# A change to a kernel

A Trainium2 kernel in raw Bass. Each change is traced through the code before it is run; then its result is given, and at the end why.

## The inputs

From the reference program:

~~~python
D_MODEL = 1024
BATCH = 1
SEQ = 512
DEPTH = 2
GRID_W = 64
CTX_LEN = 256
EPS = 1e-6
POOL_WINDOWS = (2, 4, 8, 16)
POOL_GROUPS = len(POOL_WINDOWS)
POOL_GROUP_DIM = D_MODEL // 8
POOL_WIDTH = POOL_GROUPS * POOL_GROUP_DIM
SGU_HEADS = 4
SGU_HEAD_DIM = D_MODEL // 8
SGU_WIDTH = SGU_HEADS * SGU_HEAD_DIM
CHUNK = 128
AB_IN = 2 * POOL_WIDTH + 3 * SGU_WIDTH
AB_MIX = POOL_WIDTH + SGU_WIDTH
FNET_HEADS = 4
FNET_HEAD_DIM = D_MODEL // 8
FNET_WIDTH = FNET_HEADS * FNET_HEAD_DIM
MLA_HEADS = 8
QK_NOPE = 64
QK_ROPE = 32
V_DIM = 64
Q_LORA = D_MODEL // 4
KV_LORA = D_MODEL // 8
MLA_WIDTH = MLA_HEADS * V_DIM
CD_IN = 2 * FNET_WIDTH + Q_LORA + KV_LORA + QK_ROPE + MLA_WIDTH
CD_MIX = FNET_WIDTH + MLA_WIDTH
ROPE_AXIS = QK_ROPE // 2
ROPE_BASE = 10000.0
Q_BLOCK = 128
ALPHA = (2 * DEPTH) ** 0.25
BETA = (8 * DEPTH) ** -0.25
N_EVEN = (DEPTH + 1) // 2
N_ODD = DEPTH // 2
CHUNK_2 = 64
HEAD_DIM = 64
N_HEADS_TOTAL = D_MODEL // HEAD_DIM
N_HEADS_B = N_HEADS_TOTAL // 4
def setup_inputs(seed=0):
    out = dict(first_inputs(seed))
    for name, value in second_inputs(seed + 1).items():
        if name != "x":
            out[name + "_2"] = value
    return out
def setup_inputs(seed=0):
    import zlib
    import numpy as np
    out = dict(_drawn_inputs(seed))
    spreads = {}
    factors = {'ctx': 8.0,
     'c_ctx': 5.279,
     'ab_b_mod': 8.0,
     'ab_pool_scale': 8.0,
     'ab_sgu_b': 8.0,
     'cd_b_mod': 8.0,
     'cd_q_norm': 8.0,
     'cd_kv_norm': 8.0,
     'cd_w_q_up': 6.632,
     'diff_lambda_k1_2': 8.0,
     'rel_bias_2': 2.681}
    for name, (base, spread) in spreads.items():
        noise = np.random.default_rng([zlib.crc32(name.encode()), seed]).standard_normal(out[name].shape)
        drawn = base * np.exp(spread * noise) if base else spread * noise
        out[name] = __import__('jax').numpy.asarray(drawn.astype(out[name].dtype))
    for name, factor in factors.items():
        out[name] = (out[name] * factor).astype(out[name].dtype)
    return out
~~~

## The kernel

This version passes the check below. Parts that the changes do not touch are left out, as marked.

~~~python
from contextlib import ExitStack
import math
import numpy as np
import concourse.bass as bass
from concourse import mybir
F32 = mybir.dt.float32
F32R = mybir.dt.float32r
ACT = mybir.ActivationFunctionType
ALU = mybir.AluOpType
AX = mybir.AxisListType
P = 128
D = 1024
KT = D // P
L = 512
LC = 256
LA = L + LC
NT = L // P
NC = LC // P
BANK = 512
# ... lines 20 to 23 left out
HALO = 8
FF = 2816
FT = FF // P
# ... lines 27 to 30 left out
CW = 256
RANGES = ((0, L), (L, LC))
HALVES = ((0, L // 2), (L // 2, L // 2))
# ... lines 34 to 41 left out
MIX_CHUNKS = [(("A", 0), ((0, P), (384, P))), (("C", 0), ((1920, P), (2304, P))), (("V", 0), ((768, 256),)),
              (("A", 1), ((P, P), (512, P))), (("B", 0), ((1152, P), (1408, P))), (("V", 1), ((1024, P), (2688, P))),
              (("C", 1), ((2048, P), (2432, P))), (("V", 2), ((2816, 256),)), (("V", 3), ((1664, 256),)),
              (("C", 2), ((2176, P), (2560, P))), (("B", 1), ((1280, P), (1536, P))), (("A", 2), ((256, P), (640, P)))]
ROPE_AT, ZERO_AT = (2, 0, 3, 1), (None, 1, 2, 0)
# ... lines 47 to 52 stand in the diff
AB_STEPS = [("turn", 5), ("made", 0, 0, 0), ("made", 0, 1, 0), ("mod", 8), ("v", 6, 4), ("v", 6, 5), ("end", 6), ("split", 7),
            ("group", 0, 0, 1), ("group", 0, 1, 1), ("end", 0), ("split", 1), ("sgu_w",), ("mod", 9)]
# ... lines 55 to 74 left out
    def mark(self, event):
        self.count += self.step
        self.values[event] = self.count
        return self.sem, self.step
# ... lines 79 to 87 left out
class Ring:
    def __init__(self, slots):
        self.slots, self.at = list(slots), 0
    def take(self):
        self.at += 1
        return self.slots[(self.at - 1) % len(self.slots)]
# ... lines 94 to 114 left out
    for layer in range(DEPTH):
# ... lines 116 to 157 left out
MIX_ENGINES = {"chunk": "pe", "project": "pe", "project_v": "pe", "keep": "act", "keep_v": "act", "projected": "pe", "out": "pe", "out_end": "act dve pool", "widen": "pe",
# ... lines 159 to 174 left out
    at = {letter: iter([step for step in steps if engine in MIX_ENGINES[step[0]].split()]) for letter, steps in mix_streams().items()}
    order = [next(at[letter]) for letter in MIX_LETTERS[engine]]
    assert all(next(rest, None) is None for rest in at.values())
    return order
PLAN, CHUNK = weight_plan()
# ... lines 180 to 183 left out
def build(nc, A, out):
    ctx = ExitStack()
    names = [0]
    def sb(scope, name, shape, dt=F32):
        names[0] += 1
        return scope.enter_context(nc.sbuf_tensor(f"{name}_{names[0]}", shape, dt))
    with ctx:
        signals = []
        def signal(name, step=1):
            signals.append(Signal(ctx.enter_context(nc.semaphore(name)), step))
            return signals[-1]
        vecs_landed, ident_landed = signal("vectors_landed", 16), signal("ident_landed", 16)
        x_landed, ctx_landed = [signal(f"x_landed_{i}", 16) for i in range(NT)], signal("ctx_landed", 16)
        raw_landed = [signal(f"raw_landed_{i}", 16) for i in range(2)]
# ... lines 198 to 207 left out
        psum_full = signal("psum_full")
        w_hi_made, silu_c_made, mod_row_made = signal("w_hi_made"), signal("silu_c_made"), signal("mod_row_made")
# ... lines 210 to 215 left out
        silu_made, ff_hi_made, mix_kept = signal("silu_made"), signal("ff_hi_made"), signal("mix_kept")
# ... lines 217 to 221 left out
        cols_made, mod_made, w_lo_made = signal("cols_made"), signal("mod_made"), signal("w_lo_made")
        scale_made, part_made, h_lo_made = signal("one_plus_scale_made"), signal("scaled_by_dve"), signal("h_lo_made")
        sgu_w_turned, diag_made, v_stats = signal("sgu_w_turned"), signal("gate_diag_made"), signal("v_stats_made")
        v_normed, u_gated_made, mixed = signal("v_normed"), signal("u_gated_made"), signal("mixed")
        biased, residual, kept_dve = signal("variance_biased"), signal("residual_step"), signal("latent_kept_by_dve")
# ... lines 227 to 232 stand in the diff
        consts_set, zeroed, pooled = signal("consts_set"), signal("pool_in_zeroed"), signal("pooled")
        rsqrt_made, ln_made, masked, stick_cut = (signal(n) for n in ("rsqrt_made", "ln_made", "band_masked", "stick_masked"))
        bank_of, freed = {}, {}
        psum = ctx.enter_context(nc.psum_tensor("psum", [P, 8 * BANK], F32))
        def bank(b, n=BANK, off=0):
            return psum[:, b * BANK + off:b * BANK + off + n]
        def full(event, n=BANK, off=0):
            return bank(bank_of.get(event, 0), n, off)
        def rows(event, p0, p1, n=BANK, off=0):
# ... lines 242 to 259 stand in the diff
        vec_rows = sb(vec_scope, "vec_rows", [NVEC, P])
        vec_scope.close()
        ctx_parts = ExitStack()
        ctx_hi, ctx_lo = sb(ctx_parts, "ctx_hi", [P, KT, LC], F32R), sb(ctx_parts, "ctx_lo", [P, KT, LC], F32R)
# ... lines 264 to 268 left out
        wide = [sb(ctx, "wide", [P, D]) for _ in range(2)]
        post_g, pre_g = sb(ctx, "post_g", [P, D]), sb(ctx, "pre_g", [P, D])
        first = ExitStack()
# ... lines 272 to 331 left out
        cd.close()
        cd_tail = ExitStack()
        cd_g, cd_b = sb(cd_tail, "g_row", [P, D]), sb(cd_tail, "b_row", [P, D])
# ... lines 335 to 340 stand in the diff
        ffn_scope.close()
        mix, mix_tail = ExitStack(), ExitStack()
# ... lines 343 to 381 left out
            return row.rearrange("p (m r) -> p r m", r=2)
        def tokens(h, k, off, n):
# ... lines 384 to 389 stand in the diff
        slot_of, slot_before, last_in, turns = {}, {}, {}, 0
        for key, c in CHUNK.items():
# ... lines 392 to 397 left out
        def weights(key):
            nk, n = shape_of(CHUNK[key])
# ... lines 400 to 438 left out
        def work_free(event):
# ... lines 440 to 452 left out
                return rope_step[was]
            return h_lo_made[was]
# ... lines 455 to 461 stand in the diff
            def raws_to(end):
                while loaded[0] < min(end + 1, len(PLAN)):
                    c = loaded[0]
                    name, layer, kind, c0, n, _ = PLAN[c]
                    nk, width = shape_of(c)
                    if kind == "rows":
                        src = A[name][layer][c0:c0 + 2 * P, :]
                    elif kind == "pieces":
                        src = A[name][layer][:, c0[-1][0]:c0[-1][0] + c0[-1][1]]
                    else:
                        src = A[name][layer][:, c0:c0 + n]
                    dst = raw[c % 2][:, 0:nk * width].rearrange("p (k n) -> p k n", k=nk)
                    if c > 1:
                        before = key_of[c - 2]
                        if before[0] == "mod":
                            sp.wait_ge(*psum_full["modp", before[1]])
                        else:
                            sp.wait_ge(*w_lo_made[before])
                    if kind == "pieces" and len(c0) == 2:
                        first_piece = A[name][layer][:, c0[0][0]:c0[0][0] + P]
                        sp.dma_start(dst[:, :, 0:P], first_piece.rearrange("(k p) n -> p k n", p=P)).then_inc(*raw_landed[c % 2].mark(("first", c)))
                        dst = dst[:, :, P:CW]
# ... lines 484 to 487 left out
            for name, k in VECS:
                src = A[name]
                while len(src.shape) > 1:
                    src = src.rearrange("a b -> (a b)") if len(src.shape) == 2 else src.rearrange("a b c -> (a b c)")
# ... lines 492 to 500 left out
            def late(m):
                s = m % 3 if m < 12 else 0
                before = m - 1 if m > 12 else m - 3
# ... lines 504 to 606 left out
        def tensor_program(pe):
            holder = {}
            rot = Ring(range(8))
            def claim(b, event):
                if b in holder:
                    pe.wait_ge(*freed.get(holder[b], (psum_full.sem, 1)))
                holder[b] = event
                bank_of[event] = b
                return b
            def done(m, event):
                m.then_inc(*psum_full.mark(event))
            def mm(o, lhsT, rhs, start, stop):
                return pe.matmul(o, lhsT, rhs, start=start, stop=stop, skip_group_check=True)
            def mm3(o, st_hi, st_lo, mv_hi, mv_lo, start, stop):
                mm(o, st_hi, mv_hi, start, False)
                mm(o, st_hi, mv_lo, False, False)
                return mm(o, st_lo, mv_hi, False, stop)
# ... lines 624 to 626 left out
            def end(key):
                psum_full.values["used", key] = psum_full.count
# ... lines 629 to 687 left out
            def down(s, nk, hi, lo, ready, follow):
                chunks = nk // 2
                last = [chunks - TAIL + c for c in range(TAIL)]
                for c in range(chunks - TAIL):
                    begin((s, c))
                    for i in range(NT):
                        m = down_part(s, nk, hi, lo, c, i, i * P, ready, c == 0)
                    done(m, ("chunk", s, c))
                    end((s, c))
                for i in range(NT):
                    order = last if i or chunks == TAIL else [last[0], last[2], last[3], last[1]]
                    for n, c in enumerate(order):
                        if i == 0:
                            pe.wait_ge(*w_lo_made[s, c])
                        m = down_part(s, nk, hi, lo, c, i, i * P, ready, chunks == TAIL and n == 0)
                        if s == "cd" and i == n == 0:
                            attn_turns()
                        if n == TAIL - 1:
                            done(m, ("y", s, i))
                        elif i == NT - 1:
                            done(m, ("tail", s, c))
                        if i == NT - 1:
                            end((s, c))
                    if i and follow:
                        follow(i - 1)
                rot.at = 0
# ... lines 714 to 1038 left out
            def cd_ready(i, k, h):
                if k < 4:
                    if i == 0 and h == 0:
                        pe.wait_ge(*h_lo_made["fnet", k])
                elif k == 4 and h == 0:
                    pe.wait_ge(*h_lo_made["attn", i])
            down("cd", KT, h_hi, h_lo, cd_ready, lambda i: rms_turn("cd", i))
            def first_groups(s, groups, to):
                for half_ in range(2):
                    pe.wait_ge(*h_lo_made["rt", s, 2 * half_ + 1, 1])
                    for n, (event, key, j) in enumerate(groups):
                        w = begin(key) if half_ == 0 and j == 0 else weights(key)
                        project((*event, half_), w, j * P, P, h_hi, h_lo, *HALVES[half_], rot)
                        if half_ == 0 and n == 2:
                            rms_turn(s, 3)
                        if half_ == 1 and n == 1:
                            end(groups[0][1])
                end(groups[3][1])
            def ffn(f, layer, before, more):
# ... lines 1058 to 1069 stand in the diff
                down(s, FT, *ff, ready, (lambda i: rms_turn(s, i)) if more else None)
            def mixing(layer, before):
                s = ("mix", layer)
# ... lines 1073 to 1087 left out
                def out_ready(i, k, h):
                    if h == 0 and k in (0, 3):
                        pe.wait_ge(*h_lo_made["ot", s, i, k // 3])
# ... lines 1091 to 1232 left out
        def scalar_program(act):
# ... lines 1234 to 1253 left out
            def split_at(c):
                if c < len(PLAN) and PLAN[c][5]:
                    split_hi(key_of[c])
# ... lines 1257 to 1303 left out
            def turn_square(s, t):
                act.wait_ge(*(ln_put[t] if s == "cd" else residual["x", s, t]))
                if t:
                    act.wait_ge(*psum_full["rt", s, t - 1, 1])
                act.activation(wide[1][:, :], X[:, t, :], ACT.Square, scale=D ** -0.5,
                               accum_out=stat("turn", t, 0, 1)).then_inc(*squared.mark(("turn", s, t)))
            def turn_hi(s, t):
                for h in range(2):
                    event = ("rt", s, t, h)
                    act.wait_ge(*psum_full[event])
                    act.activation(main_hi[:, 4 * h:4 * h + 4, t * P:(t + 1) * P], full(event).rearrange("p (k n) -> p k n", k=4),
                                   ACT.Copy).then_inc(*h_hi_made.mark(event))
            def residual_square(s, t):
                event = ("y", s, t)
                if t:
                    act.wait_ge(*residual["x", s, t - 1])
# ... lines 1320 to 1331 stand in the diff
                    if i == NT - 1 and s != "cd":
                        split_at(first_chunk + chunks)
                        split_at(first_chunk + chunks + 1)
                    if s != "cd":
                        sink(i)
                    if more and i:
                        turn_hi(s, i - 1)
                    if s == "cd" and i == NT - 2:
                        split_at(first_chunk + chunks)
                    if more and i < NT - 1:
                        turn_square(s, i)
                    if s == "cd" and i == NT - 2:
                        split_at(first_chunk + chunks + 1)
# ... lines 1345 to 1518 left out
            def first_groups(before, sinks, split_after):
                for half_ in range(2):
                    for n, sink in enumerate(sinks):
                        sink(half_)
                        if half_ == 0 and n == 0:
                            turn_square(before, 3)
                        if half_ == 0 and n == 1:
                            turn_hi(before, 3)
                        if half_ == 1 and n == 1:
                            split_at(split_after)
            def ffn(f, layer, before, more):
                s = ("ffn", f, layer)
                used = []
                def gate(k, half_, n):
# ... lines 1533 to 1560 stand in the diff
                    dst, scale = feature[c0]
                    event = ("feature", s, c0, half_)
                    copy(dst[:, off:off + n], event, full(event, n), mix_kept, (s, c0), scale=scale)
                sinks = [lambda half_, c0=c0: put(c0, half_, *HALVES[half_]) for c in range(2) for c0, _ in MIX_CHUNKS[c][1]]
# ... lines 1565 to 1668 left out
        def vector_program(dve):
# ... lines 1670 to 1676 left out
            def split_at(c):
                if c < len(PLAN) and PLAN[c][5]:
                    split_lo(key_of[c])
# ... lines 1680 to 1693 left out
            dve.tensor_tensor(mod_sum[:, :], ident[:, 0:2], ident[:, 32:34], ALU.add).then_inc(*mod_sum_made.mark("first"))
# ... lines 1695 to 1742 left out
                    dve.tensor_tensor(w[:, :], y[:, sl], grow[:, sl], ALU.mult).then_inc(*residual.mark(("gated", s, t, h)))
# ... lines 1744 to 1775 left out
            def turn_lo(s, t):
                for h in range(2):
                    event = ("rt", s, t, h)
                    ks, at = slice(4 * h, 4 * h + 4), slice(t * P, (t + 1) * P)
                    split_lo_of(event, main_lo[:, ks, at], full(event).rearrange("p (k n) -> p k n", k=4), main_hi[:, ks, at])
                    freed[event] = h_lo_made[event]
            def residual_add(s, t):
                event, y, w = ("y", s, t), psum[:, 2 * t * BANK:(2 * t + 2) * BANK], wide[0]
                if t == 0:
                    dve.wait_ge(*post_g_landed[s])
                dve.wait_ge(*rsqrt_made[event])
                dve.scalar_tensor_tensor(out=w[:, :], in0=y, scalar=stat("rms", t, 2, 3), in1=post_g[:, :], op0=ALU.mult,
                                         op1=ALU.mult).then_inc(*residual.mark(("normed", s, t)))
                for h in range(2):
# ... lines 1790 to 1801 stand in the diff
                    if s == "cd":
                        sink(i)
                    if more and i:
                        turn_lo(s, i - 1)
                    if s != "cd":
                        sink(i)
                    elif i == NT - 2:
                        split_at(first_chunk + chunks)
                    if more and i < NT - 1:
                        turn_scale(s, i)
                    if i == NT - 2:
                        if s != "cd":
                            split_at(first_chunk + chunks)
                        split_at(first_chunk + chunks + 1)
            def features(p):
# ... lines 1817 to 1819 left out
                dve.tensor_scalar(scale1[:, 2 * p:2 * p + 2, :], mod_ab[:, 8 + 2 * p:10 + 2 * p, :], 1.0, None, ALU.add).then_inc(*scale_made.mark(("ab", p)))
# ... lines 1821 to 1837 left out
            def v_norms(t):
                heads = [4 * t + hd for hd in range(4)]
                places = [full(("v", 6 + hd // 2, t), P, hd % 2 * P + v_place(6 + hd // 2, t)) for hd in range(4)]
# ... lines 1841 to 2054 left out
            for n in range(len(seq) + 2):
# ... lines 2056 to 2066 left out
                if 0 <= n - 1 < len(seq):
# ... lines 2068 to 2072 left out
                    dve.tensor_copy(probsT[(n - 1) % 2][:, BANK:LA], full(event, LA - BANK)).then_inc(*turned_dve.mark(("mla", hd, t)))
# ... lines 2074 to 2087 left out
            for t in range(NT):
# ... lines 2089 to 2092 left out
                dve.tensor_tensor(wv, full(event).rearrange("p (k n) -> p k n", k=4), silu_dg[:, :, t * P:(t + 1) * P],
                                  ALU.mult).then_inc(*part_made.mark(event))
# ... lines 2095 to 2101 stand in the diff
                        if half_ == 0 and n == 1:
                            turn_scale(before, 3)
# ... lines 2104 to 2109 stand in the diff
                def up(k, half_, off, n):
                    event, w = ("up", s, k, half_), work[len(used) % 3][:, 0:n]
# ... lines 2112 to 2130 stand in the diff
                first_groups(before, [lambda half_: None] * 4, CHUNK["mix_in", layer, 2])
                def lambda_sums():
                    dve.wait_ge(*lam_landed[layer])
                    for i in range(2):
                        dve.tensor_tensor(lam[:, 2 * i, :], lam[:, 2 * i, :], lam[:, 2 * i + 1, :], ALU.mult).then_inc(*lam_made.mark((s, i)))
                        dve.wait_ge(*lam_made[s, i])
                        dve.tensor_reduce(lam_s[:, i:i + 1], lam[:, 2 * i, :], AX.X, ALU.add).then_inc(*lam_made.mark(("sums", s)))
                def minus_lambda():
                    dve.wait_ge(*lam_exp[s])
                    dve.tensor_tensor(lam_s[:, 4:5], lam_s[:, 2:3], lam_s[:, 3:4], ALU.subtract).then_inc(*lam_made.mark(("difference", s)))
                    dve.wait_ge(*lam_made["difference", s])
                    dve.tensor_scalar(lam_s[:, 5:6], lam_s[:, 4:5], -1.0, -lam_init, ALU.mult, ALU.add).then_inc(*lam_made.mark(s))
# ... lines 2143 to 2265 left out
                        dve.tensor_tensor(ov, ov, sub_g[:, :].unsqueeze(1).broadcast_to([P, 4, 64]), ALU.mult).then_inc(*ob_step.mark(("done", s, t)))
# ... lines 2267 to 2282 left out
        def gpsimd_program(pool):
# ... lines 2284 to 2293 left out
            for g, window in enumerate(POOL_WINDOWS):
# ... lines 2295 to 2299 left out
                while span < window:
# ... lines 2301 to 2304 left out
                    src, side, span = dst, 1 - side, 2 * span
# ... lines 2306 to 2333 left out
            def mean_rsqrt(event, kind, t, weight=1.0):
                pool.wait_ge(*squared[event])
                pool.tensor_scalar(stat(kind, t, 1, 2), stat(kind, t, 0, 1), 1.0 / weight ** 2, EPS / weight ** 2, ALU.mult,
                                   ALU.add).then_inc(*pool_biased.mark(event))
                pool.wait_ge(*pool_biased[event])
                pool.tensor_tensor(stat(kind, t, 2, 3), stat(kind, t, 1, 2), half[:, 0:1], ALU.pow).then_inc(*rsqrt_made.mark(event))
# ... lines 2340 to 2343 left out
            for layer in range(DEPTH):
                for s in (("ffn", 1, layer), ("mix", layer), ("ffn", 2, layer)):
                    before = {"mix": ("ffn", 1, layer)}.get(s[0])
# ... lines 2347 to 2352 stand in the diff
                        for step in MIX_ORDER["pool"]:
                            if step[0] == "stick_mask":
# ... lines 2355 to 2359 left out
                                for kt in range(NT):
                                    o = STARTS[kt]
                                    pool.tensor_tensor(soft[:, o:o + P], soft[:, o:o + P], strict[:, 0, :], ALU.mult)
                                    pool.tensor_tensor(z[:, o:o + P], z[:, o:o + P], strict[:, 1, :], ALU.add).then_inc(*stick_cut.mark((s, h)))
# ... lines 2364 to 2380 left out
        block = ctx.enter_context(nc.Block())
# ... lines 2382 to 2422 left out
def kernel(**inputs):
# ... lines 2424 to 2433 left out
    A = {n: nc.dram_tensor(f"in_{n}", a.shape, mybir.dt.from_np(a.dtype), kind="ExternalInput").ap()
# ... lines 2435 to 2439 left out
~~~

## The check

Each version is built for the chip and then run in the instruction-level simulator with its race detector on. The run must end, and the outputs must be finite and agree with the reference within bounds. A version can fail by a data race, a semaphore race, a deadlock, NaN or inf, wrong values, a read of memory that it has not written, or a refusal by the build. The simulator fills memory that was never written with NaN and refuses most reads of bytes that still belong to an earlier tile. The race detector takes semaphore waits and drains, with what follows from them, as order. Queue order serves between TensorE's matmuls and transposes, except in the row-tile case below; on another engine it does not order a compute instruction's write after an earlier compute instruction's read, whatever the distance. It also counts as data races, when nothing orders them, two engines on one PSUM bank and 32-partition quadrant, reads included; two matmuls from different row tiles of one tiling mode into one bank and quadrant; and two Pool instructions in which different Q7 cores both read or both write the same 16 partitions, the cores being counted from each operand's start partition. A wait on an engine's compute instruction covers its earlier compute instructions. Most reads of SBUF or PSUM bytes last written under another tensor's name are refused, padding included.

## Change 1, to the kernel above

~~~diff
--- before.py
+++ after.py
@@ -47,6 +47,9 @@
 CD_PIECES = {n: divmod(i, 4) for i, n in enumerate((4, 6, 7, 8, 10, 12, 14, 15, 21, 22, 23, 24, 26, 27, 28, 30))}
 LATE_MOD = [("ab_w_mod", c0) for c0 in range(2 * D, 3 * D, CW)] + [("cd_w_mod", c0) for c0 in range(0, 3 * D, CW)]
 TAIL = 4
+FAST_FROM = 2
+FAST_ORDER = ((1, "A11", "a"), (6, "S2", "b"), (5, "S1", "c"), (7, "S3", "b"), (2, "A12", "a"), (3, "S4", "c"), (4, "A22", "b"))
+FAST_PLACE = {"A11": 0, "A12": 1, "A22": 2, "S1": 3, "S2": 4, "S3": 5, "S4": 6}
 STARTS = {0: 0, 1: 512, 3: 896, 2: 1024}
 SW = 1280
 MOD_FIRST = (0, 4, 1, 5, 2, 6, 3, 7)
@@ -227,6 +230,8 @@
         rope_step, maxed, turned_dve = signal("rope_step"), signal("row_max_made"), signal("probs_turned_by_dve")
         summed, gated, ff_lo_made = signal("reciprocal_made"), signal("up_gated"), signal("ff_lo_made")
         stick_dve = signal("stick_step_dve")
+        fast_rounded = signal("fast_tokens_rounded")
+        fast_summed, fast_kept, fast_mixed, fast_t = signal("fast_summed"), signal("fast_product_kept"), signal("fast_weights_mixed"), signal("fast_tokens_mixed")
         attn_put, lam_made, weighed = signal("attention_put"), signal("lambda_made"), signal("maps_weighed")
         biased_in, ob_step = signal("scores_biased"), signal("subln_step")
         pool_biased = signal("mean_biased_by_pool")
@@ -242,18 +247,27 @@
             b = bank_of.get(event, 0)
             return psum[p0:p1, b * BANK + off:b * BANK + off + n]
         raw = [sb(ctx, "raw", [P, 2048]) for _ in range(2)]
+        plain_scope = ExitStack()
+        w_plain = [[sb(plain_scope, "w_plain", [P, 2048]) for _ in range(2)][1] for _ in range(2)]
+        plain_scope.close()
         w_split = [(sb(ctx, "w_hi", [P, 2048], F32R), sb(ctx, "w_lo", [P, 2048], F32R)) for _ in range(2)]
         X = sb(ctx, "X", [P, NT, D])
         probs_scope = ExitStack()
         sb(probs_scope, "first_blocks", [P, 4, L])
         probs = [sb(probs_scope, "probs", [P, LA]) for _ in range(2)]
         probs_scope.close()
+        plain_scope = ExitStack()
+        main_plain = [sb(plain_scope, "h_plain", [P, KT, L]) for _ in range(2)][1]
+        plain_scope.close()
         main_hi = sb(ctx, "h_hi", [P, KT, L], F32R)
         main_lo = sb(ctx, "h_lo", [P, KT, L], F32R)
         cols = sb(ctx, "cols", [P, NVEC])
         ident = sb(ctx, "ident", [P, P])
         ones = sb(ctx, "ones", [P, P])
         half = sb(ctx, "minus_half", [P, 8])
+        rounded_scope = ExitStack()
+        work_rounded = [sb(rounded_scope, "work_rounded", [P, BANK], F32R) for _ in range(2)]
+        rounded_scope.close()
         work = [sb(ctx, "work", [P, BANK]) for _ in range(3)]
         stats = sb(ctx, "stats", [P, 32])
         vec_scope = ExitStack()
@@ -335,6 +349,9 @@
         cd_spare = [(sb(cd_tail, "spare_hi", [P, 2048], F32R), sb(cd_tail, "spare_lo", [P, 2048], F32R)) for _ in range(2)]
         cd_tail.close()
         first.close()
+        plain_scope = ExitStack()
+        hi_plain, ff_plain = (sb(plain_scope, n, [P, FT, L]) for n in ("ff_room", "ff_plain"))
+        plain_scope.close()
         ffn_scope = ExitStack()
         ff_hi = sb(ffn_scope, "ff_hi", [P, FT, L], F32R)
         ff_lo = sb(ffn_scope, "ff_lo", [P, FT, L], F32R)
@@ -384,6 +401,33 @@
             return h[0][:, k, off:off + n] if off < L else h[1][:, k, off - L:off - L + n]
         h_hi, h_lo = (main_hi, ctx_hi), (main_lo, ctx_lo)
         ff = ((ff_hi, None), (ff_lo, None))
+        quarter = CW
+        t_hi, t_lo, t_plain = [t[:, 8 * i:8 * i + 8, :].rearrange("p a b -> p (a b)").rearrange("p (t k n) -> p t k n", t=4, k=4)
+                               for t, i in ((ff_hi, 0), (ff_hi, 1), (hi_plain, 1))]
+        fast_room, fast_room_plain = [t[:, 16:22, :].rearrange("p a b -> p (a b)") for t in (ff_hi, hi_plain)]
+        def fast_weights(key, name):
+            n = FAST_PLACE[name]
+            if n < 4:
+                parts = [t[:, n * L:(n + 1) * L] for t in (*w_split[slot_of[key]], w_plain[slot_of[key]])]
+            elif key[0] == "gate":
+                parts = [t[:, (n - 4 + 3 * lo) * L:(n - 3 + 3 * lo) * L] for t, lo in ((fast_room, 0), (fast_room, 1), (fast_room_plain, 1))]
+            elif n < 6:
+                return [t[:, 0:4, quarter + (n - 4) * P:quarter + (n - 3) * P] for t in (main_hi, main_lo, main_plain)]
+            else:
+                parts = [t[:, :] for t in (*work_rounded, work[1])]
+            return [t.rearrange("p (k n) -> p k n", k=4) for t in parts]
+        def fast_block(key, k_half, tile):
+            return raw[CHUNK[key] % 2][:, :].rearrange("p (k n) -> p k n", k=KT)[:, 4 * k_half:4 * k_half + 4, tile * P:(tile + 1) * P]
+        def fast_tokens(product, k):
+            if product < 4:
+                k, half_ = {1: (k, 0), 2: (4 + k, 0), 3: (4 + k, 1)}[product]
+                return [t[:, k, half_ * quarter:(half_ + 1) * quarter] for t in (main_hi, main_lo)]
+            return [t[:, {5: 0, 6: 1, 7: 2, 4: 3}[product], k, :] for t in (t_hi, t_lo)]
+        def fast_stage(q, name):
+            i = ("67", "6", "1", "5").index(name)
+            return wide[q % 2][:, i * quarter:(i + 1) * quarter]
+        def fast_keys(f, layer):
+            return [(kind, f, layer, c) for c in range(FAST_FROM, FF // CW) for kind in ("gate", "up")]
         def shape_of(c):
             _, _, kind, _, n, _ = PLAN[c]
             return (2, D) if kind == "rows" else (4 if kind == "fnet" else KT, n)
@@ -455,7 +499,7 @@
         def y_bank(s, t):
             return 4 if (s, t) == ("ab_c", 1) else 2 * t
         def ff_ready(s, k):
-            return ff_lo_made["up", s, k, int(k < 2)]
+            return ff_lo_made["ff", s, k // 2]
         key_of = {c: key for key, c in CHUNK.items()}
         def sync_program(sp):
             loaded = [0]
@@ -1058,12 +1102,40 @@
                 s = ("ffn", f, layer)
                 first_groups(before, [(("gate", s, j), ("gate", f, layer, 0), j) for j in range(2)] +
                              [(("up", s, j), ("up", f, layer, 0), j) for j in range(2)], s)
-                for c in range(1, FF // CW):
+                for c in range(1, FAST_FROM):
                     for kind in ("gate", "up"):
                         w = begin((kind, f, layer, c))
                         for j in range(2):
                             project((kind, s, 2 * c + j, 0), w, j * P, P, h_hi, h_lo, 0, L, rot)
                         end((kind, f, layer, c))
+                rot.at = 2
+                for q, key in enumerate(fast_keys(f, layer)):
+                    banks = {}
+                    for product, name, to in FAST_ORDER:
+                        opens = to not in banks
+                        if opens:
+                            banks[to] = claim(rot.take(), ("fast", s, q, to))
+                        if product == 1:
+                            pe.wait_ge(*w_lo_made[key, "A1"])
+                        elif product == 6:
+                            pe.wait_ge(*w_lo_made[key, "S2"])
+                            if q == 0:
+                                pe.wait_ge(*fast_t["lo", s])
+                        elif product == 7:
+                            pe.wait_ge(*fast_kept[s, q, "6"])
+                            pe.wait_ge(*w_lo_made[key, "S3"])
+                        elif product == 2:
+                            pe.wait_ge(*fast_kept[s, q, "1"])
+                        elif product == 3:
+                            pe.wait_ge(*fast_kept[s, q, "5"])
+                            pe.wait_ge(*w_lo_made[key])
+                        elif product == 4:
+                            pe.wait_ge(*fast_kept[s, q, "67"])
+                        w = fast_weights(key, name)
+                        for k in range(4):
+                            m = mm3(bank(banks[to], quarter), w[0][:, k, :], w[1][:, k, :], *fast_tokens(product, k), opens and k == 0, False)
+                        done(m, ("fast", s, q, product))
+                    end(key)
                 def ready(i, k, h):
                     if i == 0 and h == 0:
                         pe.wait_ge(*ff_ready(s, k))
@@ -1320,12 +1392,16 @@
                 act.wait_ge(*psum_full[event])
                 act.activation(wide[0][:, :], psum[:, 2 * t * BANK:(2 * t + 2) * BANK], ACT.Square, scale=D ** -0.5,
                                accum_out=stat("rms", t, 0, 1)).then_inc(*squared.mark(event))
-            def down(s, nk, sink, more=True):
+            def down(s, nk, sink, more=True, split_ff=None):
                 first_chunk, chunks = CHUNK[s, 0], nk // 2
                 for c in range(chunks - TAIL):
                     if c:
                         split_at(first_chunk + c + 1)
+                    if split_ff:
+                        split_ff(c + 2)
                 for n in range(1, TAIL):
+                    if split_ff and n < 3:
+                        split_ff(chunks - 3 + n)
                     if s != "cd":
                         split_at(first_chunk + chunks - TAIL + n)
                 for i in range(NT):
@@ -1533,28 +1609,81 @@
                     event, u = ("gate", s, k, half_), len(used)
                     used.append((k, half_))
                     if u > 2:
-                        act.wait_ge(*ff_lo_made["up", s, *used[u - 3]])
+                        act.wait_ge(*gated["up", s, *used[u - 3]])
                     elif before == "cd":
                         act.wait_ge(*residual[max((e for e in work_order if work_number[e] % 3 == u), key=work_number.get)])
                     copy(work[u % 3][:, 0:n], event, full(event, n), silu_made, func=ACT.Silu)
-                def up(k, half_, off, n):
-                    event = ("up", s, k, half_)
-                    act.wait_ge(*gated[event])
-                    act.activation(ff_hi[:, k, off:off + n], work[used.index((k, half_)) % 3][:, 0:n], ACT.Copy).then_inc(*ff_hi_made.mark(event))
-                sinks = [lambda half_, j=j: gate(j, half_, LC) for j in range(2)]
-                sinks += [lambda half_, j=j: up(j, half_, *HALVES[half_]) for j in range(2)]
+                keys = fast_keys(f, layer)
+                def hi_blocks(key, name):
+                    if name == "A1":
+                        act.wait_ge(*raw_landed[CHUNK[key] % 2][CHUNK[key]])
+                        act.wait_ge(*psum_full["used", slot_before[key]])
+                        dst = w_split[slot_of[key]][0][:, 0:2 * L].rearrange("p (k n) -> p k n", k=KT)
+                        src = raw[CHUNK[key] % 2][:, :].rearrange("p (k n) -> p k n", k=KT)[:, :, 0:P]
+                    else:
+                        dst, src = fast_weights(key, "A22")[0], fast_block(key, 1, 1)
+                    act.activation(dst, src, ACT.Copy).then_inc(*w_hi_made.mark((key, name)))
+                def hi_mixed(key, name):
+                    act.wait_ge(*fast_mixed[key, name])
+                    dst, _, src = fast_weights(key, name)
+                    act.activation(dst, src, ACT.Copy).then_inc(*w_hi_made.mark((key, name)))
+                def keep(q, product, to, name):
+                    act.wait_ge(*psum_full["fast", s, q, product])
+                    b = bank_of.get(("fast", s, q, to), 0)
+                    act.activation(fast_stage(q, name), bank(b, quarter), ACT.Copy).then_inc(*fast_kept.mark((s, q, name)))
+                def ff_rounded(c):
+                    act.wait_ge(*psum_full["fast", s, len(keys) - 1, 7 if c < 3 else 4])
+                    act.wait_ge(*(fast_summed[s, 2 * (c - FAST_FROM) + 1, "end"] if c >= FAST_FROM else gated["up", s, 2 * c + 1, int(c == 0)]))
+                    act.activation(ff_hi[:, 2 * c:2 * c + 2, :], ff_plain[:, 2 * c:2 * c + 2, :], ACT.Copy).then_inc(*ff_hi_made.mark(("ff", s, c)))
+                sinks = [lambda half_, j=j: gate(j, half_, LC) for j in range(2)] + [lambda half_: None] * 2
                 first_groups(before, sinks, CHUNK["gate", f, layer, 1])
-                for c in range(1, FF // CW):
+                for c in range(1, FAST_FROM):
                     split_at(CHUNK["up", f, layer, c])
                     for j in range(2):
                         gate(2 * c + j, 0, L)
-                    split_at(CHUNK["up", f, layer, c] + 1)
-                    for j in range(2):
-                        up(2 * c + j, 0, 0, L)
+                act.wait_ge(*fast_t["mixed", s])
+                for i in range(4):
+                    act.activation(t_hi[:, i, :, :], t_plain[:, i, :, :], ACT.Copy).then_inc(*fast_rounded.mark((s, i)))
+                for name in ("A1", "A22"):
+                    hi_blocks(keys[0], name)
+                for name in ("S1", "S2", "S3", "S4"):
+                    hi_mixed(keys[0], name)
+                for q, key in enumerate(keys):
+                    following = keys[q + 1] if q + 1 < len(keys) else None
+                    k = 2 * key[3]
+                    if following:
+                        hi_blocks(following, "A1")
+                    else:
+                        split_at(CHUNK[s, 0])
+                    if q > 1:
+                        act.wait_ge(*fast_summed[s, q - 2, "end"])
+                    keep(q, 1, "a", "1")
+                    if following:
+                        hi_blocks(following, "A22")
+                    keep(q, 6, "b", "6")
+                    if key[0] == "up":
+                        act.wait_ge(*fast_summed[s, q - 1, "end"])
+                        rest = ff_plain[:, k:k + 2, :].rearrange("p a b -> p (a b)")[:, quarter:]
+                        act.activation(rest, rest, ACT.Silu).then_inc(*silu_made.mark(("fast", s, q - 1, "rest")))
+                    keep(q, 5, "c", "5")
+                    if following:
+                        hi_mixed(following, "S1")
+                        hi_mixed(following, "S2")
+                    keep(q, 7, "b", "67")
+                    if following:
+                        hi_mixed(following, "S3")
+                        hi_mixed(following, "S4")
+                    if key[0] == "gate":
+                        act.wait_ge(*psum_full["fast", s, q, 2])
+                        act.activation(ff_plain[:, k, 0:quarter], full(("fast", s, q, "a"), quarter), ACT.Silu).then_inc(
+                            *silu_made.mark(("fast", s, q, "first")))
+                        freed["fast", s, q, "a"] = silu_made["fast", s, q, "first"]
+                ff_rounded(0)
+                ff_rounded(1)
                 split_at(CHUNK[s, 1])
                 if f == 1:
                     act.preload_act_table_set("natural_log_exp_and_others")
-                down(s, FT, lambda i: residual_square(s, i), more)
+                down(s, FT, lambda i: residual_square(s, i), more, ff_rounded)
             def mixing(layer, before):
                 s = ("mix", layer)
                 def put(c0, half_, off, n):
@@ -1790,12 +1919,16 @@
                     freed["y", s, t, h] = residual["normed", s, t]
                 dve.wait_ge(*residual["normed", s, t])
                 dve.tensor_tensor(X[:, t, :], X[:, t, :], w[:, :], ALU.add).then_inc(*residual.mark(("x", s, t)))
-            def down(s, nk, sink, more=True):
+            def down(s, nk, sink, more=True, split_ff=None):
                 first_chunk, chunks = CHUNK[s, 0], nk // 2
                 for c in range(chunks - TAIL):
                     if c:
                         split_at(first_chunk + c + 1)
+                    if split_ff:
+                        split_ff(c + 2)
                 for n in range(1, TAIL):
+                    if split_ff and n < 3:
+                        split_ff(chunks - 3 + n)
                     if s != "cd":
                         split_at(first_chunk + chunks - TAIL + n)
                 for i in range(NT):
@@ -2095,7 +2228,7 @@
                 freed[event] = part_made[event]
                 split_lo_of(event, main_lo[:, 4:8, t * P:(t + 1) * P], wv, main_hi[:, 4:8, t * P:(t + 1) * P])
             down("cd", KT, lambda i: layer_norm("cd", i, X[:, i, :], gate_rows[:, 0, :], cd_g))
-            def first_groups(before, sinks, split_after):
+            def first_groups(before, sinks, split_after, then=None):
                 for half_ in range(2):
                     for n, sink in enumerate(sinks):
                         sink(half_)
@@ -2104,6 +2237,8 @@
                             turn_lo(before, 3)
                         if half_ == 1 and n == 1:
                             split_at(split_after)
+                            if then:
+                                then()
             def ffn(f, layer, before, more):
                 s = ("ffn", f, layer)
                 used = []
@@ -2112,19 +2247,115 @@
                     used.append((k, half_))
                     dve.wait_ge(*silu_made["gate", s, k, half_])
                     dve.wait_ge(*psum_full[event])
-                    dve.tensor_tensor(w, w, full(event, n), ALU.mult).then_inc(*gated.mark(event))
+                    dve.tensor_tensor(ff_plain[:, k, off:off + n], w, full(event, n), ALU.mult).then_inc(*gated.mark(event))
                     freed[event] = gated[event]
-                    dve.wait_ge(*ff_hi_made[event])
-                    dve.tensor_tensor(ff_lo[:, k, off:off + n], w, ff_hi[:, k, off:off + n].bitcast(F32), ALU.subtract).then_inc(*ff_lo_made.mark(event))
+                keys = fast_keys(f, layer)
+                def mix_tokens():
+                    def block(k_half, half_):
+                        return [t[:, 4 * k_half:4 * k_half + 4, half_ * quarter:(half_ + 1) * quarter].bitcast(F32) for t in (main_hi, main_lo)]
+                    t1, t2, t3, t4 = [t_plain[:, i, :, :] for i in range(4)]
+                    b11, b21 = [wide[i][:, :].rearrange("p (k n) -> p k n", k=4) for i in range(2)]
+                    dve.wait_ge(*h_lo_made["rt", before, NT - 1, 1])
+                    for dst, b in ((t1, block(0, 1)), (b11, block(0, 0)), (t3, block(1, 1)), (b21, block(1, 0))):
+                        m = dve.tensor_tensor(dst, b[0], b[1], ALU.add)
+                    m.then_inc(*fast_t.mark(("plain", s)))
+                    dve.wait_ge(*fast_t["plain", s])
+                    dve.tensor_tensor(t3, t3, t1, ALU.subtract).then_inc(*fast_t.mark(("T3", s)))
+                    dve.wait_ge(*fast_t["T3", s])
+                    dve.tensor_tensor(t1, t1, b11, ALU.subtract)
+                    dve.tensor_tensor(t2, t3, b11, ALU.add).then_inc(*fast_t.mark(("T2", s)))
+                    dve.wait_ge(*fast_t["T2", s])
+                    dve.tensor_tensor(t4, b21, t2, ALU.subtract).then_inc(*fast_t.mark(("mixed", s)))
+                def lo_blocks(key, name):
+                    dve.wait_ge(*w_hi_made[key, name])
+                    if name == "A1":
+                        dst, hi = [w_split[slot_of[key]][j][:, 0:2 * L].rearrange("p (k n) -> p k n", k=KT) for j in (1, 0)]
+                        src = raw[CHUNK[key] % 2][:, :].rearrange("p (k n) -> p k n", k=KT)[:, :, 0:P]
+                    else:
+                        hi, dst, _ = fast_weights(key, "A22")
+                        src = fast_block(key, 1, 1)
+                    dve.tensor_tensor(dst, src, hi.bitcast(F32), ALU.subtract).then_inc(*w_lo_made.mark((key, name)))
+                def lo_mixed(key, name):
+                    dve.wait_ge(*w_hi_made[key, name])
+                    if name in ("S1", "S2"):
+                        dve.wait_ge(*fast_mixed[key, "S2" if name == "S1" else "S4"])
+                    hi, lo, plain = fast_weights(key, name)
+                    dve.tensor_tensor(lo, plain, hi.bitcast(F32), ALU.subtract).then_inc(*w_lo_made.mark(key if name == "S4" else (key, name)))
+                def half_sums(q):
+                    dve.wait_ge(*fast_kept[s, q, "5"])
+                    for name in ("6", "5"):
+                        dve.tensor_tensor(fast_stage(q, name), fast_stage(q, name), fast_stage(q, "1"), ALU.add).then_inc(
+                            *fast_summed.mark((s, q, "half", name)))
+                def places(q):
+                    k = 2 * keys[q][3]
+                    if keys[q][0] == "gate":
+                        return ff_plain[:, k, quarter:L], ff_plain[:, k + 1, 0:quarter], ff_plain[:, k + 1, quarter:L]
+                    return fast_stage(q, "6"), fast_stage(q, "1"), fast_stage(q, "5")
+                def first_block(q):
+                    dve.wait_ge(*psum_full["fast", s, q, 3])
+                    dve.wait_ge(*fast_summed[s, q, "half", "5"])
+                    dve.tensor_tensor(places(q)[0], fast_stage(q, "6"), full(("fast", s, q, "c"), quarter), ALU.add).then_inc(*fast_summed.mark((s, q, "12")))
+                    freed["fast", s, q, "c"] = fast_summed[s, q, "12"]
+                def last_blocks(q):
+                    k = 2 * keys[q][3]
+                    gates = keys[q][0] == "gate"
+                    dve.wait_ge(*fast_kept[s, q, "67"])
+                    dve.tensor_tensor(places(q)[2], fast_stage(q, "5"), fast_stage(q, "67"), ALU.add).then_inc(*fast_summed.mark((s, q, "22")))
+                    if not gates:
+                        event = ("fast", s, q, "a")
+                        dve.wait_ge(*silu_made["fast", s, q - 1, "first"])
+                        dve.wait_ge(*psum_full["fast", s, q, 2])
+                        dve.tensor_tensor(ff_plain[:, k, 0:quarter], ff_plain[:, k, 0:quarter], full(event, quarter), ALU.mult).then_inc(
+                            *fast_summed.mark((s, q, "11")))
+                        freed[event] = fast_summed[s, q, "11"]
+                    event = ("fast", s, q, "b")
+                    dve.wait_ge(*psum_full["fast", s, q, 4])
+                    dve.tensor_tensor(places(q)[1], fast_stage(q, "1"), full(event, quarter), ALU.add).then_inc(
+                        *fast_summed.mark((s, q, "end" if gates else "21")))
+                    freed[event] = fast_summed[s, q, "end" if gates else "21"]
+                    if not gates:
+                        rest = ff_plain[:, k:k + 2, :].rearrange("p a b -> p (a b)")[:, quarter:]
+                        dve.wait_ge(*silu_made["fast", s, q - 1, "rest"])
+                        dve.wait_ge(*fast_summed[s, q, "21"])
+                        dve.tensor_tensor(rest, rest, wide[q % 2][:, quarter:], ALU.mult).then_inc(*fast_summed.mark((s, q, "end")))
+                def ff_rest(c):
+                    dve.wait_ge(*ff_hi_made["ff", s, c])
+                    at = slice(2 * c, 2 * c + 2)
+                    dve.tensor_tensor(ff_lo[:, at, :], ff_plain[:, at, :], ff_hi[:, at, :].bitcast(F32), ALU.subtract).then_inc(*ff_lo_made.mark(("ff", s, c)))
                 sinks = [lambda half_: None] * 2 + [lambda half_, j=j: up(j, half_, *HALVES[half_]) for j in range(2)]
-                first_groups(before, sinks, CHUNK["gate", f, layer, 1])
-                for c in range(1, FF // CW):
+                first_groups(before, sinks, CHUNK["gate", f, layer, 1], mix_tokens)
+                for c in range(1, FAST_FROM):
                     split_at(CHUNK["up", f, layer, c])
-                    split_at(CHUNK["up", f, layer, c] + 1)
+                for i in range(4):
+                    dve.wait_ge(*fast_rounded[s, i])
+                    m = dve.tensor_tensor(t_lo[:, i, :, :], t_plain[:, i, :, :], t_hi[:, i, :, :].bitcast(F32), ALU.subtract)
+                m.then_inc(*fast_t.mark(("lo", s)))
+                for name in ("A1", "A22"):
+                    lo_blocks(keys[0], name)
+                for name in ("S1", "S2", "S3", "S4"):
+                    lo_mixed(keys[0], name)
+                for c in range(1, FAST_FROM):
                     for j in range(2):
                         up(2 * c + j, 0, 0, L)
+                for q, key in enumerate(keys):
+                    following = keys[q + 1] if q + 1 < len(keys) else None
+                    if q:
+                        last_blocks(q - 1)
+                    if following:
+                        lo_blocks(following, "A1")
+                        lo_blocks(following, "A22")
+                    else:
+                        split_at(CHUNK[s, 0])
+                    half_sums(q)
+                    if following:
+                        for name in ("S1", "S2", "S3", "S4"):
+                            lo_mixed(following, name)
+                    first_block(q)
+                ff_rest(0)
+                last_blocks(len(keys) - 1)
+                ff_rest(1)
                 split_at(CHUNK[s, 1])
-                down(s, FT, lambda i: residual_add(s, i), more)
+                down(s, FT, lambda i: residual_add(s, i), more, ff_rest)
             def mixing(layer, before):
                 s = ("mix", layer)
                 lam_init = 0.8 - 0.6 * math.exp(-0.3 * layer)
@@ -2347,6 +2578,19 @@
                     if s[0] == "ffn":
                         before = ("mix", layer) if s[1] == 2 else ("cd" if layer == 0 else ("ffn", 2, layer - 1))
                     mean_rsqrt(("turn", before, 3), "turn", 3)
+                    if s[0] == "ffn":
+                        for q, key in enumerate(fast_keys(s[1], layer)):
+                            mixed_ = {name: fast_weights(key, name)[2] for name in ("S1", "S2", "S3", "S4")}
+                            pool.wait_ge(*raw_landed[CHUNK[key] % 2][CHUNK[key]])
+                            pool.wait_ge(*psum_full["used", slot_before[key]])
+                            if q == 0:
+                                pool.wait_ge(*fast_t["mixed", s])
+                            pool.tensor_tensor(mixed_["S1"], fast_block(key, 0, 1), fast_block(key, 1, 1), ALU.add).then_inc(*fast_mixed.mark((key, "S1")))
+                            pool.wait_ge(*fast_mixed[key, "S1"])
+                            pool.tensor_tensor(mixed_["S2"], mixed_["S1"], fast_block(key, 0, 0), ALU.subtract).then_inc(*fast_mixed.mark((key, "S2")))
+                            pool.tensor_tensor(mixed_["S3"], fast_block(key, 0, 0), fast_block(key, 0, 1), ALU.subtract).then_inc(*fast_mixed.mark((key, "S3")))
+                            pool.wait_ge(*fast_mixed[key, "S2"])
+                            pool.tensor_tensor(mixed_["S4"], fast_block(key, 1, 0), mixed_["S2"], ALU.subtract).then_inc(*fast_mixed.mark((key, "S4")))
                     if s[0] == "mix":
                         pool.wait_ge(*band_landed[layer])
                         pool.memset(band_bias[0:64, :, 192:256], NEG).then_inc(*masked.mark(s))
~~~

### Trace

Step 1. The hunks, in order.
- Constants: `FAST_FROM = 2`, a product order and places for seven weight blocks.
- Signals: five new ones, `fast_rounded` to `fast_t`.
- Buffers: F32 aliases `w_plain` (over w_lo), `main_plain` (over main_lo), `hi_plain`/`ff_plain` (over ff_hi/ff_lo), and F32R `work_rounded` (over work[0], work[1]).
- Helpers: `fast_weights`, `fast_block`, `fast_tokens`, `fast_stage`, `fast_keys`.
- `ff_ready`: now one mark per pair of blocks.
- Tensor: chunks 2 to 10 become seven products per key in banks a, b, c.
- Scalar: `split_ff` in `down`, rounding of tokens and weights, `keep` into wide, Silu on ff_plain.
- Vector: `split_ff`, `then`, `up` into ff_plain, token mixing, low parts, sums.
- Pool: S1 to S4 for each fast key.

Step 2. Aliases. Each `w_plain` takes the second of two [P, 2048] buffers, so it lies on w_lo of the same slot. `main_plain` is the second [P, KT, L], on main_lo. `work_rounded` has two BANK tiles just after `half`, where `work` then starts, so `work_rounded[1]` and `work[1]` are the same bytes. `ff_plain` follows a room of ff_hi's size, hence ff_lo's bytes. Nothing grows.

Step 3. Places. A1 fills 8 x 128 = 1024 = 2L columns, so A11 is place 0 and A12 place 1; A22 is place 2, S1 place 3, in total 2048. For a gate, S2, S3, S4 take six L blocks of `ff_hi[16:22]`, three hi and three lo. For an up, S2 and S3 take k 0..3, columns 256 to 511 of main. Do the products still need those tokens? `fast_tokens` reads main at (k, 0), (4+k, 0) and (4+k, 1); block (k, 1) is read by no fast product. Pool's first write there is q = 1, after `fast_t["mixed", s]` and after `psum_full["used", slot_before[key]]`. Closed if slot_before of (up, 2) is (up, 1), the two-slot alternation; its computation is left out.

Step 4. Token mixing. t1 = B12 (as hi+lo), t3 = B22; then T3 = t3 - t1, T1 = t1 - B11, T2 = T3 + B11, T4 = B21 - T2. Each dependent step has a wait on the same engine's mark ("plain", "T3", "T2"). `wide` is its scratch; ACT first writes it by `keep` after `act.wait_ge(*fast_t["mixed", s])`. That overlap is ordered.

Step 5. PSUM, q = 0. `rot.at = 2` gives a = bank 2, b = bank 3, c = bank 4; `claim` waits for the previous holder's release. Product 2 waits for kept "1", product 7 for "6", product 3 for "5", product 4 for "67", so ACT has left a bank before TensorE returns to it. The later reads by Vector wait on products 3 and 4, and bank a waits on product 2. No two engines share a bank here.

Step 6. Deadlock in a middle trip, q = 5. Vector does `last_blocks(4)`, then A1 and A22 of key 6, whose hi parts ACT makes before kept "1" and before kept "6". `half_sums(5)` needs kept "5", and S1 of key 6 is rounded after that; S2 to S4 need at most kept "67" of q = 5, whose product 7 needs kept "6" of the same trip and S3 of key 5, the latter already made. ACT's Silu of the rest waits for `fast_summed[s, 4, "end"]`, which Vector issued before. Is there a circle? None among these waits. At the last trip `following` is None and `split_at` is used on both sides.

Step 7. In-place low parts. `lo_mixed` reads plain and writes lo in the same bytes, after `w_hi_made`. S1's plain is also read by Pool for S2, and S2's for S4; `dve.wait_ge(*fast_mixed[key, "S2" if name == "S1" else "S4"])` covers both. For raw, the next load waits for `w_lo_made[key]`, marked at S4, which follows Pool's S4 and Vector's A22 read.

Step 8. Rounding the results. `ff_rounded(0..2)` overwrites ff_hi rows 0 to 5, which hold T1, T2, T3 hi, used by products 5, 6, 7; the wait is on product 7 of the last key, the fourth in order. From c = 3 the wait is on product 4. Both suffice.

Step 9. Now `work[1]`. Pool writes it for S4 of an up key: `parts = [t[:, :] for t in (*work_rounded, work[1])]`, and Pool takes index 2. The first such key is q = 1, (up, 2). Who still uses work[1] then? In the plain part `used` runs (0,0), (1,0), (0,1), (1,1), (2,0), (3,0), so the numbers modulo 3 are 0, 1, 2, 0, 1, 2. ACT's `gate(2, 0, L)` writes work[1], and Vector's `up(2, 0, 0, L)` reads all of it: `dve.tensor_tensor(ff_plain[:, k, off:off + n], w, full(event, n), ALU.mult)`.

Step 10. Is Pool's S4 of q = 1 ordered after that read? The waits that bear on it:
- `fast_t["mixed", s]`, at q = 0, marked by Vector in first_groups, before chunk 1's ups;
- `raw_landed` of its chunk, whose DMA waits for `w_lo_made` of the chunk two earlier, (up, 1), made by `split_at(CHUNK["up", f, layer, c])`, which Vector issues before the tokens' low parts and so before `up(2)`;
- `psum_full["used", slot_before[key]]`, the end of (up, 1) on TensorE, before any fast product;
- its own `fast_mixed` marks.

None names `gated["up", s, 2, 0]`. Vector's order is t_lo, the low parts of keys[0], and only then `up(2 * c + j, 0, 0, L)`.

Step 11. Could an indirect path exist? TensorE's product 1 of q = 0 claims bank 2, whose release may well be `gated` of an up of chunk 1. But Pool at q = 1 waits for (up, 1) and not for key 0; only q = 2, with key 0 before it in its slot, would inherit that. The Vector wait on the S4 mark of key 0 binds Vector, not Pool. ACT's write of work[1] in `gate(2)` is equally absent: `split_at` for (up, 1) precedes that gate on ACT, and TensorE's (up, 1) end does not need gate 2's Silu. The left-out sync lines could add a wait before this load, but none is shown.

Step 12. In time, Pool needs four tensor_tensor operations after S4 of key 0, while Vector needs one rounding and one subtraction before `up(2)`. The bytes are therefore likely intact in the simulator, so a wrong value need not appear. The detector goes by semaphores, though, and engines run independently without one, as the Trainium skill's architecture page says. The remaining up keys are safe: q = 3 waits for key 1's end, which follows the S4 reads.

Step 13. Weighing. Arithmetic, banks, raw reuse and waits otherwise close. The one access left open is Pool's write of `work[1]` at q = 1 against ACT's write and Vector's read of the same tile for gate block 2. It is present in every ffn and does not depend on timing. The forecast is a data race on work[1], with a small reserve for an ordering in the left-out lines.

Verdict before the run: it fails with a data race (chance of passing: 27 in 100).

### Result

The version failed with a data race.

~~~text
RaceCondition: Single-core race (core 0)
WRITE(work_26) without proper synchronization with prior op READ(work_26) which is DVE instruction #680, but this WRITE is only synchronized with DVE instructions through #669.
Prior Instruction I-24401 : DVE TensorTensor wait:S[psum_full]>=343 out=[dt.float32@ff_plain_111_set+1024:[[11264, 128], [1, 512]]] in=[dt.float32@work_26_set:[[512, 128], [1, 512]], dt.float32@psum_set+1024:[[4096, 128], [1, 512]]] op=AluOpType.mult  update:S[up_gated]++1
Current Instruction I-28479 :  PL TensorTensor wait:S[fast_weights_mixed]>=6 out=[dt.float32@work_26_set:[[512, 128], [1, 512]]] in=[dt.float32@raw_2_set+1024:[[2048, 128], [256, 4], [1, 128]], dt.float32@h_plain_16_set+256:[[4096, 128], [512, 4], [1, 128]]] op=AluOpType.subtract  update:S[fast_weights_mixed]++1
~~~

## Trying a fix

Steps 9 to 13 already found this fault. `work_26` is `work[1]`: DVE #680, I-24401, is `up(2, 0, 0, L)` reading it, and Pool's I-28479 is the S4 write at q = 1, ordered only through DVE #669. The repair tried here makes that write wait for `gated["up", s, 2, 0]`.

~~~diff
--- before.py
+++ after.py
@@ -2590,4 +2590,6 @@
                             pool.tensor_tensor(mixed_["S2"], mixed_["S1"], fast_block(key, 0, 0), ALU.subtract).then_inc(*fast_mixed.mark((key, "S2")))
                             pool.tensor_tensor(mixed_["S3"], fast_block(key, 0, 0), fast_block(key, 0, 1), ALU.subtract).then_inc(*fast_mixed.mark((key, "S3")))
+                            if q == 1:
+                                pool.wait_ge(*gated["up", s, 2, 0])
                             pool.wait_ge(*fast_mixed[key, "S2"])
                             pool.tensor_tensor(mixed_["S4"], fast_block(key, 1, 0), mixed_["S2"], ALU.subtract).then_inc(*fast_mixed.mark((key, "S4")))
~~~

The mark follows Vector's read, which itself waited for ACT's Silu write, so both old uses of work[1] precede Pool's first S4 there. Later up keys inherit order from TensorE's ends. Vector reaches the mark after the low parts of key 0, whose Pool sums are already issued, so no circle arises. One wait adds no space. The main risk is a second fault, in the new sums or in left-out code, that this race hid. Chance of passing: 77 in 100.

The patched version passed the check.

The run confirms that the named pair was the fault and that no other fault the check finds was hidden behind it; the patched version was not run on a chip. The patch cures the fault. It gives up only the overlap of Pool's S4 at q = 1, and what Pool issues after it, with Vector's work up to `up(2)`. S1 to S3 stay free, and no part of the change is lost. The printed lines show no other place to mend.

## Why change 1 failed

The deciding rule comes from the check: a write must be ordered by semaphore waits or drains, or by what follows from them, after an earlier read on another engine. Before the change, only ACT and Vector used the work tiles in the ffn, and ACT waited for `ff_lo_made` before it wrote one again. Pool, the new writer, had no such wait.

A chip could be harmed: the Trainium skill's architecture page calls unsynchronised access by parallel engines a real hazard. A late Vector would multiply by S4 weights instead of the Silu output. Whether timing brings it about is not run.

The trace in hindsight. Steps 9 and 10 decided it: the `work[1]` alias, the modulo-3 count and the list of Pool's waits for q = 1. Step 12 miscounts: after S4 of key 0, Vector still has three subtractions before `up(2)`, those of S2, S3 and S4, because `lo_mixed` holds S2 until `fast_mixed[key, "S4"]`, the wait that step 7 quotes. The forecast does not rest on that count.

The message bears out step 11's guess about bank 2: `psum_set+1024` is 2 × 512, so `up(2)` does read bank 2, which product 1 of q = 0 claims next. Among the up keys, q = 1 alone lacked the order, and one wait suffices.

Step 3's `slot_before` and the chunk order behind step 10's DMA wait rest on left-out lines. The message fits step 10: between #669 and #680 there is room for ten Vector instructions, and the code has four low parts of the tokens and six of key 0 between the `split_at` of (up, 1) and `up(2)`. Step 12's timing is a guess that no run shows. The pass of the patched version leaves no further fault that this check finds in the parts closed in steps 4 to 8.

To carry over. When a change lends a rotating work tile to another engine as scratch, find the tile's last reader and writer by running the rotation, and check that the new writer is ordered after both, directly or through other engines, above all at its first write, before later waits carry the order.
